# A change to a kernel

A Trainium2 kernel in Tile. Each change is traced through the code before it is run; then its result is given, and at the end why.

## The inputs

From the reference program:

~~~python
D_MODEL = 1024
BATCH = 1
SEQ = 1024
DEPTH = 1
HG_HEADS = 4
HG_DK = 128
HG_DV = 128
HG_CHUNK = 64
HG_QK_WIDTH = HG_HEADS * HG_DK
HG_V_WIDTH = HG_HEADS * HG_DV
ATT_Q_HEADS = 8
ATT_KV_HEADS = 2
ATT_GROUP = ATT_Q_HEADS // ATT_KV_HEADS
ATT_HEAD_DIM = 64
ATT_Q_WIDTH = ATT_Q_HEADS * ATT_HEAD_DIM
ATT_KV_WIDTH = ATT_KV_HEADS * ATT_HEAD_DIM
WINDOW = 128
ATT_BLOCK = 128
PROJ_SIZES = (HG_QK_WIDTH, HG_QK_WIDTH, HG_V_WIDTH, HG_V_WIDTH,
              ATT_Q_WIDTH, ATT_KV_WIDTH, ATT_KV_WIDTH, D_MODEL, D_MODEL)
PROJ_WIDTH = sum(PROJ_SIZES)
N_GROUPS = 4
EXPERTS_PER_GROUP = 8
N_EXPERTS = N_GROUPS * EXPERTS_PER_GROUP
TOP_K_IN_GROUP = 2
D_EXPERT = 512
MOE_BLOCK = 256
DN_ALPHA = (2.0 * DEPTH) ** 0.25
DN_BETA = (8.0 * DEPTH) ** -0.25
LN_EPS = 1e-5
RMS_EPS = 1e-6
NEG_INF = -1e30
kernel_name = "hybrid_hgrn2_swa_hiermoe_deepnorm"
_drawn_inputs = setup_inputs
def setup_inputs(seed: int = 0) -> dict:
    key = jax.random.key(seed)
    ks = jax.random.split(key, 20)
    n = jax.random.normal
    f32 = jnp.float32
    L = DEPTH
    return {
        "x": n(ks[0], (BATCH, SEQ, D_MODEL), f32),
        "lb_logits": 0.1 * n(ks[1], (DEPTH + 1, HG_QK_WIDTH), f32),
        "w_in": n(ks[2], (L, D_MODEL, PROJ_WIDTH), f32) * D_MODEL ** -0.5,
        "hg_norm_w": 1.0 + 0.02 * n(ks[3], (L, HG_DV), f32),
        "sinks": 0.5 * n(ks[4], (L, ATT_Q_HEADS), f32),
        "w_branch_a": n(ks[5], (L, HG_V_WIDTH, D_MODEL), f32) * HG_V_WIDTH ** -0.5,
        "w_branch_b": n(ks[6], (L, ATT_Q_WIDTH, D_MODEL), f32) * ATT_Q_WIDTH ** -0.5,
        "w_out": n(ks[7], (L, D_MODEL, D_MODEL), f32) * (D_MODEL ** -0.5 * DN_BETA),
        "ln1_g": 1.0 + 0.02 * n(ks[8], (L, D_MODEL), f32),
        "ln1_b": 0.02 * n(ks[9], (L, D_MODEL), f32),
        "router_group_w": n(ks[10], (L, D_MODEL, N_GROUPS), f32) * D_MODEL ** -0.5,
        "router_group_b": 0.01 * n(ks[11], (L, N_GROUPS), f32),
        "router_expert_w": n(ks[12], (L, D_MODEL, N_EXPERTS), f32) * D_MODEL ** -0.5,
        "router_expert_b": 0.01 * n(ks[13], (L, N_EXPERTS), f32),
        "w_exp_gate": n(ks[14], (L, N_EXPERTS, D_MODEL, D_EXPERT), f32) * D_MODEL ** -0.5,
        "w_exp_up": n(ks[15], (L, N_EXPERTS, D_MODEL, D_EXPERT), f32) * D_MODEL ** -0.5,
        "w_exp_down": n(ks[16], (L, N_EXPERTS, D_EXPERT, D_MODEL), f32) * (D_EXPERT ** -0.5 * DN_BETA),
        "ln2_g": 1.0 + 0.02 * n(ks[17], (L, D_MODEL), f32),
        "ln2_b": 0.02 * n(ks[18], (L, D_MODEL), f32),
    }
def setup_inputs(seed=0):
    import zlib
    import numpy as np
    out = dict(_drawn_inputs(seed))
    spreads = {}
    factors = {'lb_logits': 7.395,
     'hg_norm_w': 22.478,
     'sinks': 19.7,
     'router_group_b': 25.445,
     'router_expert_b': 5.706,
     'ln2_g': 8.265,
     'ln2_b': 8.349}
    for name, (base, spread) in spreads.items():
        noise = np.random.default_rng([zlib.crc32(name.encode()), seed]).standard_normal(out[name].shape)
        drawn = base * np.exp(spread * noise) if base else spread * noise
        out[name] = __import__('jax').numpy.asarray(drawn.astype(out[name].dtype))
    for name, factor in factors.items():
        out[name] = (out[name] * factor).astype(out[name].dtype)
    return out
~~~

## The kernel

This version passes the check below. Parts that the changes do not touch are left out, as marked.

~~~python
import numpy as np
import concourse.bass as bass
import concourse.tile as tile
from concourse import mybir
F32 = mybir.dt.float32
F32R = mybir.dt.float32r
I32 = mybir.dt.int32
AF = mybir.ActivationFunctionType
ALU = mybir.AluOpType
AX = mybir.AxisListType
PSUM = bass.MemoryType.PSUM
DRAM = bass.MemoryType.DRAM
T = 1024
D = 1024
NE = 32
ALPHA = 2.0 ** 0.25
LN_EPS = 1e-5
RMS_EPS = 1e-6
NEG = -1e30
FAR = 2048.0
LAST = (7, 15, 23, 31)
ORDER = tuple(e for e in range(NE) if e not in LAST) + LAST
LEVELS = (64, 32, 16, 8, 4, 2, 1)
def constants():
    r = np.arange(128)[:, None]
    c = np.arange(128)[None, :]
    parts = {}
    parts["ident"] = (r == c)
    parts["le"] = (r <= c)
    parts["lt"] = (r < c)
    parts["gt"] = (r > c)
    parts["ones"] = np.ones((128, 128))
    parts["slot"] = np.tile(np.arange(128)[None, :], (128, 1))
    parts["low"] = np.tile(np.arange(32)[None, :] - 64, (128, 1))
    parts["group"] = np.tile(np.arange(32)[None, :] // 8 - 64, (128, 1))
    parts["tok"] = np.arange(8)[None, :] * 128 + r - FAR
    for h in LEVELS[2:]:
        parts[f"lev{h}"] = (r // (2 * h) == c // (2 * h)) & (r % (2 * h) < h) & (c % (2 * h) >= h)
    slope = 2.0 ** -(np.arange(8) + 1.0)
    dist = np.mod(r - c, 128)
    parts["alibi"] = np.concatenate([-slope[2 * i + par] * dist for par in range(2) for i in range(4)], axis=1)
    where, at, arrays = {}, 0, []
    for k, a in parts.items():
        a = np.asarray(a, np.float32)
        where[k] = (at, at + a.shape[1])
        at += a.shape[1]
        arrays.append(a)
    return np.ascontiguousarray(np.concatenate(arrays, axis=1)), where
CONST, WHERE = constants()
NCORE = WHERE["tok"][1]
class Builder:
    S2 = {"ob", "as", "aph", "apl", "ach", "acl", "oT", "hq", "hk", "hl", "hv", "hg", "hkd", "hkT", "hqb", "hst", "hE", "hS", "hsq", "ho",
          "rxT", "rlT", "hh", "hth", "htl"}
    NQ = 18
    NX = 9
    NRAW = 14
    LA = 3
    def __init__(self, tc, aps):
        self.tc, self.nc, self.a = tc, tc.nc, aps
        self.pairs = {}
    def tile(self, shape, dt, tag, bufs, name=None):
        name = name or tag
        if tag in self.S2:
            tag, bufs = "s2", self.n2
        pool = self.base if tag in ("q8", "st2", "base") else self.sb
        if tag == "base":
            tag = name
        return pool.tile(list(shape), dt, name=name, tag=tag, bufs=bufs)
    def q8(self, shape, dt=F32, name="q8"):
        return self.tile(shape, dt, "q8", self.NQ, name)
    def q4(self, shape, pair, dt=F32):
        if pair in self.pairs:
            t = self.pairs.pop(pair)[:, 1024:2048]
        else:
            t = self.pairs[pair] = self.q8([128, 2048], dt, str(pair[0]))
            t = t[:, 0:1024]
        return self.shaped(t, shape)
    @staticmethod
    def shaped(t, shape):
        if len(shape) == 2:
            return t
        names = "abc"[:len(shape) - 1]
        return t.rearrange("p (%s) -> p %s" % (" ".join(names), " ".join(names)), **{n: k for n, k in zip(names, shape[1:])})
    def st2(self, shape=(128, 512)):
        return self.tile(shape, F32, "st2", 4)
    def bank(self, tag, shape=(128, 512)):
        return self.ps.tile(list(shape), F32, name=tag, tag=tag, bufs=self.banks[tag])
    def split(self, hi, lo, src, eng=None):
        self.nc.scalar.copy(hi, src)
        (eng or self.nc.vector).tensor_sub(lo, src, hi.bitcast(F32))
    def halved(self, src, eng=None):
        hi, lo = self.parts(src.shape)
        self.split(hi, lo, src, eng)
        return hi, lo
    def parts(self, shape):
        t = self.q8([128, 2048], F32R, "hl")
        return self.shaped(t[:, 0:1024], shape), self.shaped(t[:, 1024:2048], shape)
    def mm3(self, out, lh, ll, rh, rl, start, stop):
        mm = self.nc.tensor.matmul
        mm(out, lh, rh, start=start, stop=False)
        mm(out, lh, rl, start=False, stop=False)
        mm(out, ll, rh, start=False, stop=stop)
    def c(self, name):
        lo, hi = WHERE[name]
        return self.const[:, lo:hi]
    def warm(self, n):
        if n:
            ps = self.bank("mm")
            for _ in range(n):
                self.nc.tensor.matmul(ps[:, 0:128], self.c("ident"), self.c("ident"), start=True, stop=True)
    WARM = {63: 11, 65: 5, 66: 14, 67: 5}
    def pe_order(self):
        return self.tc.manual_schedule(engines={mybir.EngineType.PE})
    def all_order(self):
        e = mybir.EngineType
        return self.tc.manual_schedule(engines={e.PE, e.Activation, e.DVE, e.Pool, e.SP})
    def x4(self, shape=(128, D), dt=F32, name="x4"):
        return self.tile(shape, dt, "x4", self.NX, name)
    def setup(self):
        nc, a = self.nc, self.a
        nc.scalar.preload_act_table_set("natural_log_exp_and_others")
        self.const = self.tile([128, NCORE], F32, "base", 1, "const")
        self.mhalf = self.tile([128, 8], F32, "base", 1, "mhalf")
        nc.vector.memset(self.mhalf, -0.5)
        dr = self.dr
        self.x1d = dr.tile([T, D], F32, name="x1d")
        self.zd = dr.tile([T, D], F32, name="zd")
        self.oad = dr.tile([4, 128, T], F32, name="oad")
        self.obd = dr.tile([4, 128, T], F32, name="obd")
        self.gated = dr.tile([16, 128, T], F32, name="gated")
        self.hq = dr.tile([128, 4, T], F32, name="hqd")
        self.hk = dr.tile([128, 4, T], F32, name="hkd")
        self.hl = dr.tile([128, 4, T], F32, name="hld")
        self.hv = dr.tile([T, 512], F32, name="hvd")
        self.hg = dr.tile([T, 512], F32, name="hgd")
        self.tab = dr.tile([128, 64], F32, name="tab")
    def setup_more(self):
        nc, a = self.nc, self.a
        nc.sync.dma_start(self.const, a["const"][:, 0:NCORE])
        lo, hi = WHERE["alibi"]
        self.alibi = self.tile([128, hi - lo], F32, "alibi", 1)
        nc.sync.dma_start(self.alibi, a["const"][:, lo:hi])
        self.sink = self.tile([128, 8], F32, "sink", 1)
        nc.sync.dma_start(self.sink, a["sinks"].partition_broadcast(128))
        self.negc = self.tile([128, 1], F32, "negc", 1)
        nc.vector.memset(self.negc, NEG)
    def load_x(self, half, j):
        raw = self.q4([128, 2, 512], ("xr", half, j // 2))
        self.nc.sync.dma_start(raw, self.a["xt"][half, j])
        return raw
    def split_x(self, half, raws):
        self.xh.append([])
        self.xl.append([])
        for raw in raws:
            h, l = self.halved(raw)
            self.xh[half].append(h)
            self.xl[half].append(l)
            yield
    def xT(self, k, t0, n):
        half, o = t0 // 512, t0 % 512
        return self.xh[half][k // 2][:, k % 2, o:o + n], self.xl[half][k // 2][:, k % 2, o:o + n]
    def wload(self, c0):
        return [self.wload_half(c0, q) for q in range(2)]
    def wload_half(self, c0, q):
        raw = self.q4([128, 4, 256], ("wr", c0))
        self.nc.sync.dma_start(raw, self.a["w_in"][c0 // 256, q])
        return raw
    def wsplit(self, raws):
        return [self.wsplit_half(raw) for raw in raws]
    def wsplit_half(self, raw):
        return self.halved(raw)
    def proj_T(self, w, ct, half):
        ps = self.bank("mm")
        s = slice(ct * 128, ct * 128 + 128)
        for k in range(8):
            h, l = w[k // 4]
            xh, xl = self.xT(k, half * 512, 512)
            self.mm3(ps, h[:, k % 4, s], l[:, k % 4, s], xh, xl, k == 0, k == 7)
            yield 0.64
        return ps
    def proj_t(self, w, pair):
        ps = self.bank("mm", (128, 2, 256))
        for i in range(2):
            for k in range(8):
                h, l = w[k // 4]
                xh, xl = self.xT(k, (2 * pair + i) * 128, 128)
                self.mm3(ps[:, i], xh, xl, h[:, k % 4], l[:, k % 4], k == 0, k == 7)
                yield 0.32
        return ps
    @staticmethod
    def run(gen):
        while True:
            try:
                next(gen)
            except StopIteration as e:
                return e.value
    @staticmethod
    def weave(main, filler, total, start=0.0):
        fed, t = 0.0, 0.0
        for i, fn in enumerate(main):
            while t is not None and fed < start + i * (total - start) / len(main):
                t = next(filler, None)
                fed += t or 0.0
            fn()
        while t is not None:
            t = next(filler, None)
    def att_proj(self):
# ... lines 208 to 218 left out
        self.aq = [self.q4([128, 4, 256], ("aq", i // 2)) for i in range(4)]
        def keep(ps, ch, ct, half):
            for b in range(2):
                nc.scalar.activation(self.aq[2 * half + b][:, 2 * ch + ct], ps[:, 256 * b:256 * b + 256], AF.Copy, scale=0.125)
        def query(w, ch, half):
            for ct in range(2):
                keep(self.run(self.proj_T(w, ct, half)), ch, ct, half)
        def first():
            w, xs = [], self.split_x(0, x0)
            gens = [self.proj_T(w, ct, 0) for ct in range(2)]
# ... lines 229 to 239 left out
        for _ in self.split_x(1, x1):
# ... lines 241 to 247 left out
        self.av = self.tile([128, 8, 2, 2, 64], F32R, "av", 1)
        self.ksh = self.tile([128, 2, 2, 128], F32R, "ksh", 1)
        self.ksl = self.tile([128, 2, 2, 128], F32R, "ksl", 1)
# ... lines 251 to 265 left out
    def attention(self):
        nc = self.nc
        lo, hi = slice(0, 64), slice(64, 128)
        V = {}
        def prep(n):
            o = (n % 2) * 128
            q = self.aq[n // 2]
            qs = self.tile([128, 2, 4, 128], F32R, "aqs", 2)
# ... lines 274 to 285 left out
        def scores(n, g):
# ... lines 287 to 293 left out
            s = self.tile([128, 4, 128], F32, "as", 2)
# ... lines 295 to 305 left out
            m = self.tile([128, 4], F32, "am", 2)
            nc.vector.tensor_reduce(m, s, axis=AX.X, op=ALU.max)
            nc.vector.tensor_tensor(m, m, self.sink[:, g::2], op=ALU.max)
            sk = self.tile([128, 4], F32, "ask", 2)
            nc.vector.tensor_sub(sk, self.sink[:, g::2], m)
            nm = self.tile([128, 4], F32, "anm", 2)
            nc.vector.tensor_scalar(nm, m, -1.0, None, op0=ALU.mult)
            nc.scalar.activation(sk, sk, AF.Exp)
            den = self.tile([128, 4], F32, "ad", 2)
# ... lines 315 to 320 left out
        def turn(n, g):
# ... lines 322 to 325 left out
            parts = [self.tile([128, 4, 128], F32R, nm, 2) for nm in ("aph", "apl")]
            self.split(*parts, pt)
            V["p", n, g] = [(n, parts)]
            if n:
                le, gt = (self.c(nm)[:, None, :].to_broadcast([128, 4, 128]) for nm in ("le", "gt"))
                own = [self.tile([128, 4, 128], F32R, nm, 2) for nm in ("ach", "acl")]
# ... lines 332 to 335 left out
        def values(n, g):
# ... lines 337 to 342 left out
            if g == 0:
                V["o", n] = self.tile([128, 4, 128], F32, "oT", 3)
            o = V["o", n][hi if g else lo]
            low = self.tile([128, 4, 128], F32, "ob", 2)[lo]
# ... lines 347 to 358 left out
    def out_T(self, src, dst, n, tag):
        nc = self.nc
        ps = self.bank(tag, (128, 4, 128))
        for k in range(4):
            nc.tensor.transpose(ps[:, k], src[:, k * 128:k * 128 + 128], self.c("ident"))
        t = self.tile([128, 4, 128], F32, "oT", 3)
        nc.scalar.copy(t, ps)
        self.store_T(t, dst, n)
    def store_T(self, t, dst, n):
        self.nc.sync.dma_start(dst.rearrange("k p t -> p k t")[:, :, n * 128:n * 128 + 128], t)
    def hg_consts(self):
        nc, a = self.nc, self.a
        l = self.tile([128, 2, 4], F32, "lbl", 1)
        nc.sync.dma_start(l, a["lb"].rearrange("n (h p) -> p n h", p=128))
        m = self.tile([128, 4], F32, "lbm", 1)
# ... lines 374 to 378 left out
        self.lb = self.tile([128, 4], F32, "lb", 1)
        self.om = self.tile([128, 4], F32, "om", 1)
        nc.vector.tensor_mul(self.lb, l[:, 0], m)
        nc.vector.tensor_scalar(self.om, self.lb, -1.0, 1.0, op0=ALU.mult, op1=ALU.add)
        self.nw = self.tile([128, 128], F32, "base", 1, "nw")
# ... lines 384 to 400 left out
    def token_rows(self, d, pair, c0):
        return d.rearrange("(n p) c -> p n c", p=128)[:, 2 * pair:2 * pair + 2, c0:c0 + 256]
    def forget(self, c0, w):
        nc = self.nc
        for half in range(2):
            for ct in range(2):
                hd = (c0 - 512) // 128 + ct
                ts = slice(half * 512, half * 512 + 512)
                ps = yield from self.proj_T(w, ct, half)
                e = self.st2()
                nc.scalar.activation(e, ps, AF.Exp, scale=-1.0)
                nc.scalar.activation(e, e, AF.Ln, bias=1.0)
                nc.scalar.activation(e, e, AF.Exp, scale=-1.0)
                nc.vector.tensor_scalar(e, e, self.om[:, hd:hd + 1], self.lb[:, hd:hd + 1], op0=ALU.mult, op1=ALU.add)
                lf = self.st2()
                nc.scalar.activation(lf, e, AF.Ln)
                nc.vector.tensor_scalar(e, e, -1.0, 1.0, op0=ALU.mult, op1=ALU.add)
                nc.sync.dma_start(self.hk[:, hd, ts], e)
                nc.sync.dma_start(self.hl[:, hd, ts], lf)
    def query(self, c0, w):
        for half in range(2):
            for ct in range(2):
                ps = yield from self.proj_T(w, ct, half)
                e = self.silu(ps, (128, 512))
                self.nc.sync.dma_start(self.hq[:, c0 // 128 + ct, half * 512:half * 512 + 512], e)
    def value(self, c0, w):
        for pair in range(4):
            ps = yield from self.proj_t(w, pair)
            e = self.st2((128, 2, 256))
            self.nc.scalar.copy(e, ps)
            self.nc.sync.dma_start(self.token_rows(self.hv, pair, c0 - 1024), e)
    def gate(self, c0, w):
        for pair in range(4):
            ps = yield from self.proj_t(w, pair)
            e = self.silu(ps, (128, 2, 256))
            ev = e.rearrange("p i (h v) -> p (i h) v", v=128)
            self.nc.vector.tensor_mul(ev, ev, self.nw[:, None, :].to_broadcast([128, 4, 128]))
            self.nc.sync.dma_start(self.token_rows(self.hg, pair, c0 - 1536), e)
    def branch_gate(self, c0, w):
        nc = self.nc
        for ct in range(2):
            for half in range(2):
                ps = yield from self.proj_T(w, ct, half)
                e = self.st2()
                nc.scalar.activation(e, ps, AF.Tanh, scale=0.5)
                nc.vector.tensor_scalar(e, e, 0.5, 0.5, op0=ALU.mult, op1=ALU.add)
                nc.sync.dma_start(self.gated[(c0 - 2816) // 128 + ct, :, half * 512:half * 512 + 512], e)
    def silu(self, ps, shape):
        nc = self.nc
        e = self.st2(shape)
        nc.scalar.activation(e, ps, AF.Tanh, scale=0.5)
        nc.vector.tensor_scalar(e, e, 0.5, 0.5, op0=ALU.mult, op1=ALU.add)
        nc.vector.tensor_mul(e, e, ps)
        return e
    def hgrn(self):
        nc = self.nc
        mm = nc.tensor.matmul
        V = {}
        lo, hi = WHERE[f"lev{LEVELS[2]}"][0], WHERE["lev1"][1]
        lev = self.tile([128, hi - lo], F32, "lev", 1)
        nc.sync.dma_start(lev, self.a["const"][:, lo:hi])
        def mask(name):
            m = self.c("ident") if name == 0 else lev[:, WHERE[f"lev{name}"][0] - lo:WHERE[f"lev{name}"][1] - lo]
            return m.bitcast(I32)[:, None, :].to_broadcast([128, 4, 128])
        def load(n):
            t0 = slice(n * 128, n * 128 + 128)
            for nm, src in (("hl", self.hl[:, :, t0]), ("hk", self.hk[:, :, t0]), ("hq", self.hq[:, :, t0]),
                            ("hv", self.hv[t0].rearrange("p (h k) -> p h k", h=4)),
                            ("hg", self.hg[t0].rearrange("p (h k) -> p h k", h=4))):
                V[nm, n] = self.tile([128, 4, 128], F32, nm, 2)
                nc.sync.dma_start(V[nm, n], src)
        def prep_diag(n):
            V["st", n] = self.tile([128, 4, 128], F32, "hst", 1)
            nc.gpsimd.memset(V["st", n], 0.0)
        def diag(n):
            pp = self.bank("pb", (128, 4, 128))
            for hd in range(4):
                mm(pp[:, hd], V["hk", n][:, hd], V["hq", n][:, hd], start=True, stop=True)
            nc.vector.copy_predicated(V["st", n], mask(0), pp)
        def prep_level(n, h):
            q, kT, b = V["hq", n], V["hk", n], V["hl", n]
            ns = 4 * (64 // h)
            def view(t):
                return t.rearrange("p h (s two x) -> p (h s) two x", two=2, x=h)
            e = self.tile([128, 4, 128], F32, "hE", 2)
            ev, bv, qv, kv = view(e), view(b), view(q), view(kT)
            ref = bv[:, :, 0, h - 1:h].to_broadcast([128, ns, h])
            nc.scalar.activation(ev[:, :, 1], bv[:, :, 1], AF.Exp)
            if h > 1:
                nc.vector.tensor_sub(ev[:, :, 0], ref, bv[:, :, 0])
                nc.scalar.activation(ev[:, :, 0], ev[:, :, 0], AF.Exp)
                nc.vector.tensor_mul(ev[:, :, 0], ev[:, :, 0], kv[:, :, 0])
            else:
                nc.gpsimd.tensor_copy(ev[:, :, 0], kv[:, :, 0])
            nc.vector.tensor_mul(ev[:, :, 1], ev[:, :, 1], qv[:, :, 1])
            nc.vector.tensor_add(bv[:, :, 1], bv[:, :, 1], ref)
            V["e", n, h] = e
        def level(n, h):
            e, st = V.pop(("e", n, h)), V["st", n]
            pp = self.bank("pb", (128, 4, 128))
            for hd in range(4):
                if h == 64:
                    mm(pp[0:64, hd, 64:128], e[:, hd, 0:64], e[:, hd, 64:128], start=True, stop=True)
                elif h == 32:
                    mm(pp[0:32, hd, 32:64], e[:, hd, 0:32], e[:, hd, 32:64], start=True, stop=True)
                    mm(pp[64:96, hd, 96:128], e[:, hd, 64:96], e[:, hd, 96:128], start=True, stop=True)
                else:
                    mm(pp[:, hd], e[:, hd], e[:, hd], start=True, stop=True)
            if h == 64:
                nc.scalar.copy(st[0:64, :, 64:128], pp[0:64, :, 64:128])
            elif h == 32:
                nc.scalar.copy(st[0:32, :, 32:64], pp[0:32, :, 32:64])
                nc.scalar.copy(st[64:96, :, 96:128], pp[64:96, :, 96:128])
            else:
                nc.vector.copy_predicated(st, mask(h), pp)
        def prep_decay(n):
            b = V["hl", n]
            kdT = self.tile([128, 4, 128], F32, "hkT", 1)
            for hd in range(4):
                nc.scalar.activation(kdT[:, hd], b[:, hd], AF.Exp, scale=-1.0, bias=b[:, hd, 127:128])
            nc.vector.tensor_mul(kdT, kdT, V["hk", n])
            qb = self.tile([128, 4, 128], F32, "hqb", 1)
            nc.scalar.activation(qb, b, AF.Exp)
            ebl = self.tile([128, 4], F32, "hebl", 2)
            nc.gpsimd.tensor_copy(ebl, qb[:, :, 127])
            nc.vector.tensor_mul(qb, qb, V["hq", n])
            V["d", n] = kdT, qb, ebl
        def decay(n):
            kdT, _, _ = V["d", n]
            kp = self.bank("pb", (128, 4, 128))
            for hd in range(4):
                nc.tensor.transpose(kp[:, hd], kdT[:, hd], self.c("ident"))
            kd = self.tile([128, 4, 128], F32, "hkd", 1)
            nc.scalar.copy(kd, kp)
            V["kd", n] = kd
        def state(n):
            kd, v, ebl = V.pop(("kd", n)), V["hv", n], V["d", n][2]
            sp = self.bank("pb", (128, 4, 128))
            for hd in range(4):
                mm(sp[:, hd], kd[:, hd], v[:, hd], start=True, stop=True)
            S = self.tile([128, 4, 128], F32, "hS", 2)
            if n == 0:
                nc.scalar.copy(S, sp)
            else:
                for hd in range(4):
                    nc.vector.scalar_tensor_tensor(S[:, hd], V["S", n - 1][:, hd], ebl[:, hd:hd + 1], sp[:, hd],
                                                   op0=ALU.mult, op1=ALU.add)
            V["S", n] = S
        def output(n):
            st, v, qb, gt = V.pop(("st", n)), V["hv", n], V["d", n][1], V["hg", n]
            op = self.bank("pb", (128, 4, 128))
            for hd in range(4):
                mm(op[:, hd], st[:, hd], v[:, hd], start=True, stop=n == 0)
                if n:
                    mm(op[:, hd], qb[:, hd], V["S", n - 1][:, hd], start=False, stop=True)
            sq = self.tile([128, 4, 128], F32, "hsq", 1)
            nc.scalar.activation(sq, op, AF.Square)
            ss = self.tile([128, 4], F32, "hss", 2)
            nc.vector.tensor_reduce(ss, sq, axis=AX.X, op=ALU.add)
            self.rsqrt(ss, 1.0 / 128, RMS_EPS)
            o = self.tile([128, 4, 128], F32, "ho", 2)
            for hd in range(4):
                nc.vector.scalar_tensor_tensor(o[:, hd], op[:, hd], ss[:, hd:hd + 1], gt[:, hd], op0=ALU.mult, op1=ALU.mult)
            V["o", n] = o
        def out(n):
            self.out_T(V.pop(("o", n)).rearrange("p h d -> p (h d)"), self.oad, n, "pb")
        none = lambda: None
        groups = []
        for n in range(8):
            at = 11 * n
            groups.append((at, lambda n=n: prep_diag(n), lambda n=n: diag(n)))
            for i, h in enumerate(reversed(LEVELS)):
                pre = lambda n=n, h=h: prep_level(n, h)
                if i == 3 and n < 7:
                    pre = lambda n=n, h=h: (load(n + 1), prep_level(n, h))
                groups.append((at + 1 + i, pre, lambda n=n, h=h: level(n, h)))
            groups.append((at + 8, lambda n=n: prep_decay(n), lambda n=n: decay(n)))
# ... lines 578 to 580 left out
        groups.sort(key=lambda t: t[0])
        load(0)
        ahead = 2
        for _, pre, _ in groups[:ahead]:
            pre()
        def group(i):
            if i + ahead < len(groups):
                groups[i + ahead][1]()
            groups[i][2]()
        return [lambda i=i: group(i) for i in range(len(groups))]
    def rsqrt(self, ap, scale, eps):
        nc = self.nc
        nc.vector.tensor_scalar(ap, ap, scale, eps, op0=ALU.mult, op1=ALU.add)
        nc.gpsimd.tensor_tensor(ap, ap, self.mhalf[:, 0:ap.shape[1]], op=ALU.pow)
    def mixing_loads(self):
# ... lines 596 to 599 left out
        def load_wab(jt, when):
            raw = self.q4([128, 2, 4, 128], ("wab", jt // 2))
            for i in range(2):
                self.nc.sync.dma_start(raw[:, i], wv[i][:, :, jt * 128:jt * 128 + 128])
            self.at(2 * when, lambda: self.halves(self.wab, jt, raw), True)
        def load_o(b, half, nm, j):
            raw = self.q4([128, 2, 512], ("o", nm))
            d = self.obd if nm == "b" else self.oad
            self.nc.sync.dma_start(raw, d.rearrange("k p t -> p k t")[:, 2 * j:2 * j + 2, half * 512:half * 512 + 512])
            self.at(2 * b + 2, lambda: self.halves(self.ot, (nm, j), raw))
        def load_gates(half, jt):
            self.gates[jt] = []
            for b in range(2):
                g = self.st2()
                nc.sync.dma_start(g, self.gated[8 * b + jt, :, half * 512:half * 512 + 512])
                self.gates[jt].append(g)
        return load_wab, load_o, load_gates
    def at(self, b, fn, first=False):
        d = self.stages.setdefault(b, [])
        d.insert(0 if first else len(d), fn)
    def halves(self, dst, key, raw, eng=None):
        dst[key] = self.halved(raw, eng)
    def mixing_start(self):
        load_wab, load_o, load_gates = self.loads = self.mixing_loads()
        def first():
            for j in range(4):
                load_o(-2, 0, "ba"[j // 2], j % 2)
        def second():
            for fn in self.stages.pop(-2):
                fn()
            for jt in range(2):
                load_wab(jt, -1)
            load_gates(0, 0)
        def third():
            for fn in self.stages.pop(-2):
                fn()
            load_wab(2, 1)
        return first, second, third
    def mixing(self):
        nc = self.nc
        g1, b1 = self.x4(name="ln1_g"), self.x4(name="ln1_b")
        self.wr = self.tile([128, 8, 36], F32, "wr", 1)
        self.br = self.tile([36, 1], F32, "br", 1)
        def constants():
            for t, name in ((g1, "ln1_g"), (b1, "ln1_b")):
                nc.sync.dma_start(t, self.a[name].partition_broadcast(128))
            nc.sync.dma_start(self.wr, self.a["w_r"].rearrange("(k p) c -> p k c", p=128))
            nc.sync.dma_start(self.br, self.a["b_r"][:, None])
# ... lines 648 to 650 left out
        self.rank = self.tile([128, 8, 2], F32, "rank", 1)
        self.eid = self.tile([128, 8, 2], F32, "eid", 1)
        self.wt = self.tile([128, 8, 2], F32, "wt", 1)
        wov = self.a["w_out"].rearrange("(k p) c -> p k c", p=128)
        wo, xr, mg, u, before = {}, {}, {}, {}, {}
        wab, ot, gates, stages, halves = self.wab, self.ot, self.gates, self.stages, self.halves
        load_wab, load_o, load_gates = self.loads
        def at(d, b, fn):
            d.setdefault(b, []).append(fn)
        def load_wo(b, p):
            raw = self.q4([128, 2, 512], ("wo", p // 2))
            c, kp = p // 4, p % 4
            self.nc.sync.dma_start(raw, wov[:, 2 * kp:2 * kp + 2, c * 512:c * 512 + 512])
            self.at(2 * b + 2, lambda: halves(wo, p, raw, nc.gpsimd))
        def load_xr(i):
            xr[i] = self.x4(name="xr")
            nc.sync.dma_start(xr[i], self.a["x"][i * 128:i * 128 + 128, :])
# ... lines 668 to 680 left out
            def post():
                ga, gb = gates.pop(jt)
                nc.vector.tensor_mul(ga, ga, pss[0])
                nc.vector.tensor_mul(gb, gb, pss[1])
                nc.vector.tensor_add(ga, ga, gb)
                mh, ml = mg[jt // 2]
                self.split(mh[:, jt % 2], ml[:, jt % 2], ga)
            return post
        def project(b, i, c):
# ... lines 690 to 697 left out
            if c == 0:
                u[i] = self.x4(name="u"), self.tile([128, 2, 6], F32, "lst", 2)
            def post():
                t, st = u[i]
                cs = slice(c * 512, c * 512 + 512)
                nc.vector.scalar_tensor_tensor(t[:, cs], xr[i][:, cs], ALPHA, ps, op0=ALU.mult, op1=ALU.add)
                nc.vector.bn_stats(st[:, c], t[:, cs])
                if c == 1:
                    mv = self.stats(st, LN_EPS)
                    self.at(2 * b + 2, lambda: norm(2 * b + 2, i, t, mv), True)
            return post
        def norm(b, i, t, mv):
# ... lines 710 to 715 left out
            for n, d in enumerate(batch[1]):
# ... lines 717 to 719 left out
                elif i == batch[0][-1]:
                    self.late_stages.setdefault(b + d, []).append(fn)
        def store(i, t):
            for d in (self.x1d, self.zd):
                nc.sync.dma_start(d[i * 128:i * 128 + 128, :], t)
# ... lines 725 to 771 left out
    def stats(self, st, eps):
        mv = self.tile([128, 2], F32, "lmv", 2)
        self.nc.vector.bn_aggr(mv, st)
        self.rsqrt(mv[:, 1:2], 1.0, eps)
        return mv
    def scale(self, t, mv, g, b, c):
        stt = self.nc.vector.scalar_tensor_tensor
        cs = slice(c * 512, c * 512 + 512)
        stt(t[:, cs], t[:, cs], mv[:, 0:1], g[:, cs], op0=ALU.subtract, op1=ALU.mult)
        stt(t[:, cs], t[:, cs], mv[:, 1:2], b[:, cs], op0=ALU.mult, op1=ALU.add)
    def bcast(self, name, tag):
        t = self.x4(name=name)
        self.nc.sync.dma_start(t, self.a[name].partition_broadcast(128))
        return t
    def small(self, n, nm, bufs=1):
        return self.tile([128] + (list(n) if isinstance(n, tuple) else [n]), F32, "r" + nm, bufs)
    BATCHES = ((0, 1), (4, 5, 6, 10, 14)), ((2, 3), (4, 5, 6, 10, 14)), ((4, 5), (2, 3, 4, 6, 7)), ((6, 7), (1, 2, 2, 3, 4))
    def router(self, batch):
        nc, vec, t = self.nc, self.nc.vector, self.small
        V = {}
        low = self.c("low")
        n = len(batch)
        lT = self.tile([36, n, 128], F32, "rlT", 1)
        def turn(i, x1):
            V["xT", i] = []
            for j in range(2):
                ps = self.bank("pb", (128, 4, 128))
                for k in range(4):
                    nc.tensor.transpose(ps[:, k], x1[:, (4 * j + k) * 128:(4 * j + k + 1) * 128], self.c("ident"))
                xT = self.tile([128, 4, 128], F32, "rxT", 2)
                nc.scalar.copy(xT, ps)
                V["xT", i].append(xT)
        def logits(i, _):
            lg = self.pa[0:36, 0:128]
            for j, xT in enumerate(V.pop(("xT", i))):
                for k in range(4):
                    nc.tensor.matmul(lg, self.wr[:, 4 * j + k], xT[:, k], start=j + k == 0, stop=j == 1 and k == 3)
            nc.scalar.activation(lT[:, i - batch[0]], lg, AF.Identity, bias=self.br)
        def first_max(vals, w, nm, ix):
            mx = t((n, 1), nm + "m")
            vec.tensor_reduce(mx, vals, axis=AX.X, op=ALU.max)
            c = t((n, w), nm + "c")
            for k in range(n):
                vec.scalar_tensor_tensor(c[:, k], vals[:, k], mx[:, k], low[:, 0:w], op0=ALU.is_ge, op1=ALU.mult)
            vec.tensor_reduce(ix, c, axis=AX.X, op=ALU.min)
            return mx
# ... lines 818 to 881 left out
                    vec.tensor_scalar(at[:, k, j], self.c("slot"), self.rank[:, b0 + k, j:j + 1], None, op0=ALU.is_equal)
            V["t"] = at, pay
        def enter():
            at, pay = V["t"]
            for k in range(n):
                for j in range(2):
                    nc.tensor.matmul(self.table, at[:, k, j], pay[:, k, j].rearrange("p c e -> p (c e)"),
                                     start=batch[k] + j == 0, stop=batch[k] == 7 and j == 1)
        return turn, logits, choose, place, enter
    def slots(self):
# ... lines 892 to 895 left out
        self.gi = self.tile([128, 32], I32, "base", 1, "gi")
        self.tw = self.tile([128, 32], F32, "base", 1, "tw")
# ... lines 898 to 901 left out
        self.V = {}
# ... lines 903 to 906 left out
        mx = self.tile([128, 1], F32, "cmx", 1)
        nc.vector.tensor_reduce(mx, cn, axis=AX.X, op=ALU.max)
        self.most = self.tile([128, 1], I32, "base", 1, "cmi")
        nc.vector.tensor_copy(self.most, mx)
        self.warm(20)
    def column(self, t, e):
        x = ORDER[e]
        return t[:, x:x + 1]
    def gather(self, e):
        if e < NE:
            self.gather_rows(self.xg[e % 2], self.x1d, e)
    def gather_rows(self, to, rows, e):
        self.nc.gpsimd.indirect_dma_start(to, None, rows, bass.IndirectOffsetOnAxis(ap=self.column(self.gi, e), axis=0),
                                          bounds_check=T - 1, oob_is_err=False)
    def accumulate(self, idx, y):
        self.nc.gpsimd.indirect_dma_start(self.zd, bass.IndirectOffsetOnAxis(ap=idx, axis=0), y, None,
                                          bounds_check=T - 1, oob_is_err=False, compute_op=ALU.add)
    def first_pieces(self):
        self.pieces = []
        def gu(e):
            self.pieces.extend((e, m, kp) for m in ("w_g", "w_u") for kp in range(4))
        def d(e):
            self.pieces.extend((e, "w_d", k) for k in range(4))
        gu(0)
        for e in range(NE - 1):
            gu(e + 1)
            d(e)
        d(NE - 1)
        self.raws, self.fetched = {}, []
    def whole(self, e, m):
        return e == NE - 1 or e == NE - 2 and m != "w_d"
    def fetch(self, first=False):
        n = len(self.fetched)
        if 2 * n >= len(self.pieces) or first and n >= self.NRAW:
            return
        e, m, k = self.pieces[2 * n]
        r = self.q8([128, 2, D] if m == "w_d" else [128, 4, 512], name="er")
        ins = self.nc.sync.dma_start(r, self.a[m][ORDER[e], k // 2])
        if n >= self.DEEP:
            self.after(ins, self.fetched[n - self.DEEP])
        self.fetched.append(ins)
        self.raws[n] = r
    DEEP = 4
    def after(self, ins, other, why="order"):
        D_ = mybir.DependencyInfo(mybir.DependencyClass.Sync, mybir.DependencyReason.DATA)
        self.tc.add_manual_dep(getattr(ins, "ins", ins), getattr(other, "ins", other).name, D_, reason=why)
    def turn_x(self, e):
        nc = self.nc
        if e >= NE:
            return
        x = self.xg[e % 2]
        pss = []
        for j in range(2):
            ps = self.bank("pb", (128, 4, 128))
            for k in range(4):
                nc.tensor.transpose(ps[:, k], x[:, (4 * j + k) * 128:(4 * j + k + 1) * 128], self.c("ident"))
            pss.append(ps)
        def post():
            whole = self.whole(e, "w_g")
            xh = self.x4([128, 8, 128], F32 if whole else F32R, "xh")
            xl = None if whole else self.x4([128, 8, 128], F32R, "xl")
            for j, ps in enumerate(pss):
                if whole:
                    nc.scalar.copy(xh[:, 4 * j:4 * j + 4], ps)
                else:
                    self.split(xh[:, 4 * j:4 * j + 4], xl[:, 4 * j:4 * j + 4], ps)
            self.V["x", e] = xh, xl
            self.gather(e + 2)
        return post
    def turn_h(self, e):
        nc = self.nc
        hh = self.V.pop(("h", e))
        ps = self.bank("pb", (128, 4, 128))
        for k in range(4):
            nc.tensor.transpose(ps[:, k], hh[:, k * 128:k * 128 + 128], self.c("ident"))
        def post():
            if self.whole(e, "w_d"):
                th, tl = self.tile([128, 4, 128], F32, "hth", 2), None
                nc.scalar.copy(th, ps)
            else:
                th = self.tile([128, 4, 128], F32R, "hth", 2)
                tl = self.tile([128, 4, 128], F32R, "htl", 2)
                self.split(th, tl, ps)
            self.V["hT", e] = th, tl
        return post
    def product(self, out, xh, xl, h, l, start, stop):
        if l is None:
            self.nc.tensor.matmul(out, xh, h, start=start, stop=stop)
        else:
            self.mm3(out, xh, xl, h, l, start, stop)
    def piece(self, e, m, k):
        nc = self.nc
        part = lambda t, *i: None if t is None else t[(slice(None),) + i]
        if m == "w_d":
            th, tl = self.V["hT", e]
            if k == 0:
                self.V["d", e] = self.bank("mm"), self.bank("mm")
            if e == NE - 1:
                if k < 3:
                    return None
                todo = [(c, j) for c in range(2) for j in range(4)]
            else:
                todo = [(c, k) for c in range(2)]
            for c, j in todo:
                h, l = self.V["w", e, m, j]
                cs = slice(512 * c, 512 * c + 512)
                self.product(self.V["d", e][c], th[:, j], part(tl, j), h[:, 0, cs], part(l, 0, cs), j == 0, j == 3)
            return (lambda: self.result(e)) if k == 3 else None
        h, l = self.V.pop(("w", e, m, k))
        if k == 0:
            self.V[m, e] = self.bank("mm")
        ps = self.V[m, e]
        xh, xl = self.V["x", e]
        for i in range(2):
            self.product(ps, xh[:, 2 * k + i], part(xl, 2 * k + i), h[:, i], part(l, i), k + i == 0, k == 3 and i == 1)
        if k < 3:
            return None
        def post():
            if m == "w_g":
                hh = self.tile([128, 512], F32, "hh", 2)
                nc.scalar.activation(hh, ps, AF.Silu)
                self.V["h", e] = hh
            else:
                hh = self.V["h", e]
                nc.vector.tensor_mul(hh, hh, ps)
        return post
    def result(self, e):
        nc = self.nc
        pss = self.V.pop(("d", e))
        tw = self.column(self.tw, e)
        if e >= NE - len(LAST):
            self.finish(e, pss, tw)
            return
        y = self.x4(name="y")
        for j, ps in enumerate(pss):
            nc.scalar.activation(y[:, j * 512:j * 512 + 512], ps, AF.Copy, scale=tw)
        self.accumulate(self.column(self.gi, e), y)
    def halve(self, i):
        if i >= len(self.pieces):
            return
        raw = self.raws[i // 2]
        n = raw.shape[1] // 2
        raw = raw[:, n * (i % 2):n * (i % 2) + n]
        self.V[("w",) + self.pieces[i]] = (raw, None) if self.whole(*self.pieces[i][:2]) else self.halved(raw)
    def step(self, at, fn):
        self.steps.setdefault(int(at), []).append(fn)
    def moe(self):
        n = len(self.pieces)
        post = self.turn_x(0)
        self.warm(6)
        post()
        self.steps = {}
        def turn(i, fn):
            post = fn()
            self.step(i + 1, post)
        at = {p: i for i, p in enumerate(self.pieces)}
        turns = {3: [lambda: self.turn_x(1)]}
        for e in range(NE):
            g = at[e, "w_u", 3] + 4
            turns.setdefault(g, []).append(lambda e=e: self.turn_h(e))
            if e + 2 < NE:
                turns.setdefault(at[e, "w_d", 1], []).append(lambda e=e: self.turn_x(e + 2))
        self.final(at[NE - len(LAST) - 1, "w_d", 3])
        for i in range(n):
            self.halve(i + self.LA)
            self.now = i
            for fn in self.steps.pop(i, []):
                fn()
            for fn in turns.pop(i, []):
                turn(i, fn)
            post = self.piece(*self.pieces[i])
            if post:
                self.step(i + 1 + (i < n - 4), post)
            if i % 2:
                self.fetch()
        while self.steps:
            self.now = min(self.steps)
            for fn in self.steps.pop(self.now):
                fn()
    def final(self, first):
        nc = self.nc
        self.zs, self.zf, self.stores = [], {}, []
        def constants():
            self.g2 = self.bcast("ln2_g", "x4")
            self.b2 = self.bcast("ln2_b", "x4")
        def load(i):
            z = self.q4([128, D], ("z", i // 2))
            nc.sync.dma_start(z, self.zd[i * 128:i * 128 + 128, :])
            self.zs.append(z)
        def rows(e):
            self.zf[e] = self.q4([128, D], ("zf", e // 2))
            self.gather_rows(self.zf[e], self.zd, e)
        def sums(i):
            s = self.tile([128, 1], F32, "fs", 3)
            nc.scalar.activation(self.x4(name="w"), self.zs[i], AF.Copy, accum_out=s)
            return s
        def store(i):
            self.stores.append(nc.sync.dma_start(self.a["out"][i * 128:i * 128 + 128, :], self.zs[i]))
        self.step(first - 1, constants)
        for i in range(8):
            self.step(first + 6 + i, lambda i=i: load(i))
            self.step(first + 14 + 3 * i, lambda i=i: self.norm2(self.zs[i], sums(i), lambda: store(i)))
        for j in range(len(LAST)):
            self.step(first + 6 + j, lambda j=j: rows(NE - len(LAST) + j))
        self.stored = first + 14 + 3 * 7 + 3
    def norm2(self, z, s, then):
        nc, vec = self.nc, self.nc.vector
        m, v = self.tile([128, 1], F32, "fm", 3), self.tile([128, 1], F32, "fv", 3)
        if s.shape[1] == 2:
            vec.tensor_scalar(m, s[:, 0:1], s[:, 1:2], -1.0 / D, op0=ALU.add, op1=ALU.mult)
        else:
            vec.tensor_scalar(m, s, -1.0 / D, None, op0=ALU.mult)
        def square():
            nc.scalar.activation(self.x4(name="w"), z, AF.Square, bias=m, accum_out=v)
        def gain():
            self.rsqrt(v, 1.0 / D, LN_EPS / ALPHA ** 2)
            vec.scalar_tensor_tensor(z, z, m, self.g2, op0=ALU.add, op1=ALU.mult)
        def shift():
            vec.scalar_tensor_tensor(z, z, v, self.b2, op0=ALU.mult, op1=ALU.add)
            then()
        square()
        self.step(self.now + 1, gain)
        self.step(self.now + 2, shift)
    def finish(self, e, pss, tw):
        nc = self.nc
        z, s = self.zf[e], self.tile([128, 2], F32, "fs2", 3)
        for j, ps in enumerate(pss):
            c = slice(j * 512, j * 512 + 512)
            nc.vector.scalar_tensor_tensor(z[:, c], ps, tw, z[:, c], op0=ALU.mult, op1=ALU.add, accum_out=s[:, j:j + 1])
        def write():
            ins = nc.gpsimd.indirect_dma_start(self.a["out"], bass.IndirectOffsetOnAxis(ap=self.column(self.gi, e), axis=0), z, None,
                                               bounds_check=T - 1, oob_is_err=False)
            for other in self.stores:
                self.after(ins, other)
        self.norm2(z, s, lambda: self.step(max(self.stored, self.now), write) if self.now < self.stored else write())
    def overflow(self):
        tc, nc = self.tc, self.nc
        rv = nc.values_load(self.most[0:1, 0:1], min_val=0, max_val=T, skip_runtime_bounds_check_because="counts of T tokens")
        with tc.If(rv > 128):
            with tc.For_i(128, rv, 128):
                self.next_places()
                with tc.For_i(0, NE, 1) as e:
                    self.more(e)
    def next_places(self):
# ... lines 1151 to 1153 left out
        for i in range(8):
            for j in range(2):
# ... lines 1156 to 1161 left out
                vec.tensor_scalar(at, self.c("slot"), self.rank[:, i, j:j + 1], None, op0=ALU.is_equal)
                nc.tensor.matmul(tab, at, pay.rearrange("p c e -> p (c e)"), start=i + j == 0, stop=i == 7 and j == 1)
        out = self.small(64, "otab", 1)
        vec.tensor_scalar(out[:, 0:32], tab[:, 0:32], FAR, None, op0=ALU.add)
        vec.tensor_copy(out[:, 32:64], tab[:, 32:64])
        nc.sync.dma_start(self.tab, out)
    def more(self, e):
        nc = self.nc
        tb = self.tile([128, 2, 1], F32, "otb", 1)
        nc.sync.dma_start(tb, self.tab.rearrange("p (c e) -> p c e", c=2)[:, :, bass.ds(e, 1)])
        ix = self.tile([128, 1], I32, "oix", 1)
# ... lines 1173 to 1184 left out
        for nm in ("w_g", "w_u"):
            ps = self.bank("mm")
            for k in range(8):
                w = self.st2()
# ... lines 1189 to 1191 left out
        hh = self.tile([128, 512], F32, "hh", 2)
# ... lines 1193 to 1197 left out
        hT = self.tile([128, 4, 128], F32, "rxT", 2)
        nc.scalar.copy(hT, ps)
        y = self.x4()
        for j in range(2):
            ps = self.bank("mm")
            for k in range(4):
                w = self.st2()
                wv = self.a["w_d"][bass.ds(e, 1), k // 2].rearrange("o p i c -> (o p) i c")
                nc.sync.dma_start(w, wv[:, k % 2, j * 512:j * 512 + 512])
                nc.tensor.matmul(ps, hT[:, k], w, start=k == 0, stop=k == 3)
            nc.scalar.activation(y[:, j * 512:j * 512 + 512], ps, AF.Copy, scale=tb[:, 1])
        self.accumulate(ix, y)
    def build(self):
        pool = self.tc.tile_pool
        with pool(name="base", bufs=1) as self.base, pool(name="dr", bufs=1, space=DRAM) as self.dr:
# ... lines 1213 to 1230 left out
            with pool(name="sb3", bufs=1, reuse_waits="tile") as self.sb:
# ... lines 1232 to 1238 left out
                with pool(name="ps4", bufs=1, space=PSUM, reuse_waits="tile") as self.ps, self.all_order():
                    self.moe()
def blocks(w):
    n = 2048 // w.shape[2]
    return np.ascontiguousarray(w.reshape(NE, 2, n, 128, w.shape[2]).transpose(0, 1, 3, 2, 4))
# ... lines 1244 to 1266 left out
def kernel(**inputs):
    import concourse.bacc as bacc
    from concourse.bass_utils import run_bass_kernel_spmd as run
    nc = bacc.Bacc("TRN2", target_bir_lowering=False, num_devices=1)
    arr = arrays(inputs)
    aps = {k: nc.dram_tensor(k, v.shape, F32, kind="ExternalInput").ap() for k, v in arr.items()}
    out = nc.dram_tensor("out", (1, T, D), F32, kind="ExternalOutput").ap()
    aps["out"] = out.rearrange("b t d -> (b t) d")
    with tile.TileContext(nc) as tc:
        Builder(tc, aps).build()
    return run(nc, [arr], core_ids=[0]).results[0]["out"]
~~~

## The check

Each version is built for the chip and then run in the instruction-level simulator with its race detector on. The run must end, and the outputs must be finite and agree with the reference within bounds. A version can fail by a data race, a semaphore race, a deadlock, NaN or inf, wrong values, a read of memory that it has not written, or a refusal by the build. The simulator fills memory that was never written with NaN and refuses most reads of bytes that still belong to an earlier tile. Tile gives a tile its slot at its first write; tiles of one tag take their slots in the order in which the code first writes them, while other ready work may be reordered; a deadlock over slots is found when the kernel is built.

## Change 1, to the kernel above

~~~diff
--- before.py
+++ after.py
@@ -20,6 +20,7 @@
 FAR = 2048.0
 LAST = (7, 15, 23, 31)
 ORDER = tuple(e for e in range(NE) if e not in LAST) + LAST
+RUNS = [slice(b, b + 32) for b in range(0, 128, 32)]
 LEVELS = (64, 32, 16, 8, 4, 2, 1)
 def constants():
     r = np.arange(128)[:, None]
@@ -461,7 +462,11 @@
         nc.sync.dma_start(lev, self.a["const"][:, lo:hi])
         def mask(name):
             m = self.c("ident") if name == 0 else lev[:, WHERE[f"lev{name}"][0] - lo:WHERE[f"lev{name}"][1] - lo]
-            return m.bitcast(I32)[:, None, :].to_broadcast([128, 4, 128])
+            return m.bitcast(I32)
+        def keep(st, name, pp):
+            for b in RUNS:
+                m = mask(name)[b, b][:, None, :].to_broadcast([32, 4, 32])
+                nc.vector.copy_predicated(st[b, :, b], m, pp[b, :, b])
         def load(n):
             t0 = slice(n * 128, n * 128 + 128)
             for nm, src in (("hl", self.hl[:, :, t0]), ("hk", self.hk[:, :, t0]), ("hq", self.hq[:, :, t0]),
@@ -469,14 +474,17 @@
                             ("hg", self.hg[t0].rearrange("p (h k) -> p h k", h=4))):
                 V[nm, n] = self.tile([128, 4, 128], F32, nm, 2)
                 nc.sync.dma_start(V[nm, n], src)
+        def blocks(out, l, r):
+            for b in RUNS:
+                mm(out[b, b], l[:, b], r[:, b], start=True, stop=True)
         def prep_diag(n):
             V["st", n] = self.tile([128, 4, 128], F32, "hst", 1)
             nc.gpsimd.memset(V["st", n], 0.0)
         def diag(n):
             pp = self.bank("pb", (128, 4, 128))
             for hd in range(4):
-                mm(pp[:, hd], V["hk", n][:, hd], V["hq", n][:, hd], start=True, stop=True)
-            nc.vector.copy_predicated(V["st", n], mask(0), pp)
+                blocks(pp[:, hd], V["hk", n][:, hd], V["hq", n][:, hd])
+            keep(V["st", n], 0, pp)
         def prep_level(n, h):
             q, kT, b = V["hq", n], V["hk", n], V["hl", n]
             ns = 4 * (64 // h)
@@ -505,14 +513,14 @@
                     mm(pp[0:32, hd, 32:64], e[:, hd, 0:32], e[:, hd, 32:64], start=True, stop=True)
                     mm(pp[64:96, hd, 96:128], e[:, hd, 64:96], e[:, hd, 96:128], start=True, stop=True)
                 else:
-                    mm(pp[:, hd], e[:, hd], e[:, hd], start=True, stop=True)
+                    blocks(pp[:, hd], e[:, hd], e[:, hd])
             if h == 64:
                 nc.scalar.copy(st[0:64, :, 64:128], pp[0:64, :, 64:128])
             elif h == 32:
                 nc.scalar.copy(st[0:32, :, 32:64], pp[0:32, :, 32:64])
                 nc.scalar.copy(st[64:96, :, 96:128], pp[64:96, :, 96:128])
             else:
-                nc.vector.copy_predicated(st, mask(h), pp)
+                keep(st, h, pp)
         def prep_decay(n):
             b = V["hl", n]
             kdT = self.tile([128, 4, 128], F32, "hkT", 1)
@@ -1066,7 +1074,8 @@
             turns.setdefault(g, []).append(lambda e=e: self.turn_h(e))
             if e + 2 < NE:
                 turns.setdefault(at[e, "w_d", 1], []).append(lambda e=e: self.turn_x(e + 2))
-        self.final(at[NE - len(LAST) - 1, "w_d", 3])
+        first = at[NE - len(LAST) - 1, "w_d", 3]
+        self.final(first)
         for i in range(n):
             self.halve(i + self.LA)
             self.now = i
@@ -1077,8 +1086,9 @@
             post = self.piece(*self.pieces[i])
             if post:
                 self.step(i + 1 + (i < n - 4), post)
-            if i % 2:
-                self.fetch()
+            if i % 2 and (i > first + 1 or 2 * len(self.fetched) < first + 20):
+                for _ in range(1 if i < first + 4 else 2):
+                    self.fetch()
         while self.steps:
             self.now = min(self.steps)
             for fn in self.steps.pop(self.now):
@@ -1104,14 +1114,14 @@
             self.stores.append(nc.sync.dma_start(self.a["out"][i * 128:i * 128 + 128, :], self.zs[i]))
         self.step(first - 1, constants)
         for i in range(8):
-            self.step(first + 6 + i, lambda i=i: load(i))
-            self.step(first + 14 + 3 * i, lambda i=i: self.norm2(self.zs[i], sums(i), lambda: store(i)))
+            self.step(first + 2 + 2 * (i // 2), lambda i=i: load(i))
+            self.step(first + 18 + 2.4 * i, lambda i=i: self.step(self.now + 1, lambda s=sums(i): self.norm2(self.zs[i], s, lambda: store(i))))
         for j in range(len(LAST)):
-            self.step(first + 6 + j, lambda j=j: rows(NE - len(LAST) + j))
-        self.stored = first + 14 + 3 * 7 + 3
+            self.step(first + 3 + j, lambda j=j: rows(NE - len(LAST) + j))
+        self.stored = int(first + 18 + 2.4 * 7) + 6
     def norm2(self, z, s, then):
         nc, vec = self.nc, self.nc.vector
-        m, v = self.tile([128, 1], F32, "fm", 3), self.tile([128, 1], F32, "fv", 3)
+        m, v = self.tile([128, 1], F32, "fm", 4), self.tile([128, 1], F32, "fv", 4)
         if s.shape[1] == 2:
             vec.tensor_scalar(m, s[:, 0:1], s[:, 1:2], -1.0 / D, op0=ALU.add, op1=ALU.mult)
         else:
@@ -1124,9 +1134,8 @@
         def shift():
             vec.scalar_tensor_tensor(z, z, v, self.b2, op0=ALU.mult, op1=ALU.add)
             then()
-        square()
-        self.step(self.now + 1, gain)
-        self.step(self.now + 2, shift)
+        for n, fn in ((1, square), (2, gain), (4, shift)):
+            self.step(self.now + n, fn)
     def finish(self, e, pss, tw):
         nc = self.nc
         z, s = self.zf[e], self.tile([128, 2], F32, "fs2", 3)
~~~

### Trace

1. The diff, hunk by hunk.
   - `RUNS`: four 32-wide slices at 0, 32, 64, 96.
   - `mask` returns a 2-D mask; `keep` does four `copy_predicated` calls on diagonal 32x32 blocks of `st` and a "pb" bank.
   - `blocks` issues four M=32, N=32 matmuls per head in `diag` and in the levels h<=16.
   - `moe`: `first` is named; fetches are gated by `i > first + 1 or 2 * len(self.fetched) < first + 20`, one or two at a time. Tag q8.
   - `final`: z loads and row gathers come earlier (q8 tiles, DRAM `zd`), sums and norms are moved, `stored` changes.
   - `norm2`: "fm" and "fv" get 4 bufs; square, gain and shift go to now+1, +2, +4.

2. Do the 32-wide blocks cover every masked element? The h=16 mask requires `r // 32 == c // 32`. Smaller h stays inside smaller blocks, and ident lies on the diagonal. `keep` reads `pp[b, :, b]`, for all four heads exactly what `mm(out[b, b], ...)` wrote. The off-diagonal part of `st` comes from `memset` and the h=64 and h=32 copies, as before. Coverage is complete.

3. Are the block matmuls legal in one bank? Outputs start at partitions 0, 32, 64, 96, which the Trainium skill (TensorE: Matmul & The Clock Gate) gives as the column tile positions. All rows are used (K=128), so there is only one row tile. Each matmul has `start=True, stop=True`, so no partial sum is lost when bits are cleared. In `copy_predicated` the mask, `st` and `pp` all start in the same quadrant. Shapes are [32,4,32] on all three. This closes.

4. Piece indices. gu(0) is 0..7, gu(e+1) starts at 8+12e, d(e) at 16+12e. So `first` = at[27,"w_d",3] = 16+324+3 = 343. Then gu(29) is 344..351, d(28) 352..355, gu(30) 356..363, d(29) 364..367, gu(31) 368..375, d(30) 376..379, d(31) 380..383. Pieces 356..363, 368..375 and 380..383 are whole; 352..355 are halved and take an "hl" tile in q8.

5. Fetch counts. The initial calls are in lines left out, but `first and n >= self.NRAW` caps them at 14. With 14, the count after odd i was 14+(i+1)/2. With the gate, 181 gives 362 < 363, so it reaches 182 at i=335 and holds at 337..343. An initial count of 10 or more also reaches 182 by 343. Then i=345: one, 183. i=347: `1 if i < first + 4` is false, so two, 185. i=349: 187. i=351: 189. Raws 0..188 exist after i=351. Every `halve` finds its raw.

6. z and zf tiles in q8. `load(i)` is at step 345+2*(i//2): pairs open at 345, 347, 349, 351, four q8 tiles by 351. `rows` is at 346..349 with key `e // 2`, so 28,29 share one tile and 30,31 another: two tiles, opened at 346 and 348. Six slots are held.

7. Do 18 slots suffice at i=352, where the first line is `self.halve(355)`? Pieces through 354 are halved. Raw 177 holds 354 and 355 and is still unread for 355. Raws 177..188 are all live: 12. With the six z and zf tiles that is 18 = `NQ`. The hl tiles of 352..354 can drain through PE and thereby make room for raws 187 and 188, which come earlier in tag order. The hl tile for 355 is the nineteenth.

8. Can any of the 18 be released without that hl tile?
   - Raw 177 needs the copy and subtraction of halve(355) itself.
   - Raws 178..188 serve pieces 356..377. The whole ones are read by PE after piece 355, which needs hl 355; PE is in code order under `all_order`. The halved ones are copied by ACT after halve(355).
   - z tiles are first read by `sums(i)` at 361 or later on ACT, behind the blocked `nc.scalar.copy(hi, src)`.
   - zf of 28 is used in `finish(28)` at step 357, which needs piece 355's product.
   
   Nothing frees a slot, so this is a cycle.

9. Does the same count fit the earlier code? There, at halve(355), 190 raws were fetched, so 177..189 are 13. Loads 0,1,2 (349..351) hold two z tiles, and rows hold two. 13+4 = 17, plus hl 355 makes 18. It fits exactly, with halve(356) onward whole until 364. The later z pairs at 353 and 355 wait only for tiles that can be freed: raw 177 once halve(355) has read it, hl 355 and whole raws. The count model agrees with the passing code. The change has one raw fewer and two z tiles more, a net of one too many.

10. Does the earlier z load also read too early? Piece 343 returns `result(27)`, placed by `self.step(i + 1 + (i < n - 4), post)` at 345. `self.step(first + 2 ...)` puts load(0) and load(1) in `steps[345]` before the loop starts, ahead of it in the list. So they read rows 0..255 of `zd` before `self.accumulate` of expert ORDER[27]=30. Rows of those tokens that no LAST expert rewrites would miss that contribution. This is a second fault, visible only in a run.

11. Norm timing. sums are at 361, 363, 365, 368, 370, 373, 375, 377. norm2 follows at +1, square +2, gain +3, shift and store +5, the last at 382. `stored` = int(377.8)+6 = 383, so every store is recorded before a `write`. The inner default `s=sums(i)` is evaluated in the outer step, and `i` is bound there. "fs" lives about one step with 3 bufs. At 369 two norm2 calls meet (tile 3 and finish(29)); with those from 366 and 371, "fv" holds at most four. These close.

12. Weighing. The hgrn edit looks sound, its riskiest access being the partition-96 block. The stale `zd` read would give finite wrong rows, but only once the kernel runs. The q8 shortage in steps 7 and 8 follows from fixed code order and tag order on every schedule, and is met when slots are assigned at build. The forecast is a deadlock over q8 slots at halve(355), ahead of the wrong values.

Verdict before the run: it deadlocks (chance of passing: 3 in 100).

### Result

The version deadlocked.

~~~text
DeadlockException: Deadlock detected!
Tile hl_12998 (needed by I-12999, InstTensorCopy from kernel.py::90) is waiting for a slot of tag 'q8' of pool 'base' (bufs=18); all of that tag's slots are held by er_12646, er_12679, er_12713, er_12744, er_12764, er_12904, er_12934, er_12936, er_12969, er_12971, er_12994, er_12996, z_12889, z_12922, z_12955, z_12985, zf_12909, zf_12941.
If the tiles on a line above must be live at the same time, raise bufs= for their tag or give some of them another tag.
  line 1284, in kernel: with tile.TileContext(nc) as tc:
~~~

## Trying a fix

Steps 7 and 8 found this: the message lists 12 er, four z and two zf tiles, all 18 q8 slots, with hl_12998 for piece 355 waiting. Step 10's early zd read shares the load line. Opening each z pair two steps later must supply one slot and follow `result(27)`.

~~~diff
--- before.py
+++ after.py
@@ -1115,5 +1115,5 @@
         self.step(first - 1, constants)
         for i in range(8):
-            self.step(first + 2 + 2 * (i // 2), lambda i=i: load(i))
+            self.step(first + 4 + 2 * (i // 2), lambda i=i: load(i))
             self.step(first + 18 + 2.4 * i, lambda i=i: self.step(self.now + 1, lambda s=sums(i): self.norm2(self.zs[i], s, lambda: store(i))))
         for j in range(len(LAST)):
~~~

At halve(355) only three z pairs are open: 12 + 3 + 2 + 1 = 18, which fits. The first load, at 347, follows the accumulate at 345. The fourth pair comes at 353; at halve(364) PE can still read whole pieces 361 to 363 and free raws 180 and 181. The remaining risks are the exact fit and a value fault in the block matmuls or norm timing that the deadlock hid. Chance of passing: 85 in 100.

The patched version passed the check.

The pass confirms that 18 slots of `q8` suffice once each z pair opens two steps later, and the order of the first load after `result(27)` follows from the code. It does not test a shift of one step, and the patched version was not run on a chip. The patch cures the fault and gives up two steps of the z prefetch; the rest of the change stays.

## Why change 1 failed

The rule comes from the check's text and the message: tiles of one tag take slots in written order, and a tile whose slot can be freed only by work behind it never gets one. Before the change the first z load came at step 349, so by step 9's count, which rests on left-out lines, the z and zf tiles still left a slot for the `hl` of piece 355.

The second rule is for DRAM: a load sees only the writes that the code issues before it. Steps 349 onward came after the accumulate at step 345, and so does the patched load at 347.

On a chip. The build stops while the instructions are being ordered, so no program exists and nothing reaches a chip.

The trace in hindsight. The forecast was right. Steps 7 and 8 decided it, and the absence of any `hl` among the holders settles that the tiles of pieces 352 to 354 could drain. Step 5's initial fetches and step 9's count of 13 raws rest on lines left out; step 5's total of 189 holds for any even or odd start from 10 to 14. Step 10's second fault was never run, since the build of the failing version stopped first.

To carry over. When a change moves prefetches or loads that share one slot tag, count the live tiles at each step in code order, including whether the consumer's own new tile is written before or after that step's loads. Check too that each moved load of `zd` still follows the last accumulate it must see.
